# One hybrid attention and recurrent layer with a routed mixture of experts

A Trainium2 kernel in raw Bass, and a series of changes to it. Each change is traced through the code, then its result is given.

The kernel normalises 264 tokens, runs attention and a gated linear recurrence, and then sends each token to four of 32 experts. Rows are grouped in items of up to 64: one item per expert and up to 16 overflow items, whose number is read at run time from `ovi`. For each item the sync engine streams weights into the 12 slots of `ring`, gpsimd gathers rows of `xn_d` into `xg` and scatter-adds `y_sb` into the outputs, and the tensor engine runs the gate/up and down matmuls. The scalar and vector engines apply the activation between the two, and the vector engine applies the row weights after the down matmuls. Each engine runs its own program, and only hand-placed semaphore waits, counted by the item index `q` in the item loops, order one engine or DMA against another.

## The inputs

The reference program's inputs, by name, type and shape:

~~~text
x_prompt: float32 [1, 256, 1024]
x_sample: float32 [8, 1, 1024]
cache_k: float32 [1, 8, 128, 2, 64]
cache_v: float32 [1, 8, 128, 2, 64]
state_conv: float32 [1, 8, 3, 512]
state_h: float32 [1, 8, 512]
g_mix_norm: float32 [1, 1024]
w_in: float32 [1, 1024, 1792]
g_q_norm: float32 [1, 64]
g_k_norm: float32 [1, 64]
attn_sinks: float32 [1, 8]
conv_w: float32 [1, 4, 512]
conv_b: float32 [1, 512]
w_lru_a: float32 [1, 8, 64, 64]
b_lru_a: float32 [1, 8, 64]
w_lru_x: float32 [1, 8, 64, 64]
b_lru_x: float32 [1, 8, 64]
lru_lambda: float32 [1, 512]
g_attn_out: float32 [1, 512]
g_rnn_out: float32 [1, 512]
w_out: float32 [1, 1024, 1024]
g_ffn_norm: float32 [1, 1024]
w_router: float32 [1, 1024, 32]
b_router: float32 [1, 32]
w_gate_up: float32 [1, 32, 1024, 2048]
b_gate_up: float32 [1, 32, 2048]
w_down: float32 [1, 32, 1024, 1024]
b_down: float32 [1, 32, 1024]
~~~

## The kernel

This version passes the check below. Parts that the changes do not touch are left out, as marked.

~~~python
from contextlib import ExitStack
import concourse.bass as bass
from concourse import mybir
F32 = mybir.dt.float32
I32 = mybir.dt.int32
U32 = mybir.dt.uint32
ALU = mybir.AluOpType
ACT = mybir.ActivationFunctionType
AX = mybir.AxisListType.X
P = 128
D = 1024
KT = D // P
NP_ = 256
NS = 8
T = NP_ + NS
TT = 88
NT = T // TT
HD = 64
NC = 4
DG = 512
E = 32
TK = 4
FF = 1024
D_IN = 1792
CAP = 64
N_OVER = 16
ITEMS = E + N_OVER + 1
SLOTS = 12
BIG = 1 << 20
EPS = 1e-6
SCALE = HD ** -0.5
LRU_C = 8.0
LIMIT = 7.0
ALPHA = 1.702
CONST_SIZES = [("ident", 128), ("blk64", 128), ("mean512", 128), ("rot", 128), ("cos", T), ("sin", T),
               ("mask", 256), ("iota", E), ("tri", TT), ("ones", TT), ("diag", NS), ("sel", 6 * 64)]
COFF = {}
# ... lines 38 to 41 left out
NCONST = _at
R_CONV, R_H0, R_CW, R_CB, R_BA, R_BX, R_LAM, R_GR, R_GA, N_VROWS = 0, 24, 32, 36, 37, 38, 39, 40, 41, 42
def hybrid_layer(nc, a, o, scratch):
    ctx = ExitStack()
    with ctx:
        def sb(name, shape, dt=F32):
            return ctx.enter_context(nc.sbuf_tensor(name, shape, dt))
        def sem(name):
            return ctx.enter_context(nc.semaphore(name))
# ... lines 51 to 56 left out
        vT = sb("vT", [P, T])
        xe = sb("xe", [P, NC, 3 + NP_])
        xs = sb("xs", [P, NC, NS])
        yT = sb("yT", [P, NC, T])
        xc = sb("xc", [P, NC, T])
        bd = sb("bd", [P, 2, NC, P])
        vec = sb("vec", [P, NC, N_VROWS])
        vgq = sb("vgq", [P, 2])
        small = sb("small", [P, 64])
        smx = sb("smx", [P, 4, 16])
        kv_new = sb("kv_new", [P, 3, P])
        meta = sb("meta", [P, ITEMS, 4], I32)
        pay = sb("pay", [TT, NT * TK, 4], I32)
        rowi = sb("rowi", [TT, NT * TK], I32)
# ... lines 71 to 74 left out
        sink_s = sb("sink_s", [64, 1])
        qbd = sb("qbd", [P, NS, 8])
        ps = ctx.enter_context(nc.psum_tensor("ps", [P, 8, 512], F32))
        def cc(name, p0=0, p1=P):
            return con[p0:p1, COFF[name][0]:COFF[name][1]]
# ... lines 80 to 82 left out
        def tail(n0, *shape):
            n = shape[0] * shape[1]
            base = KT * D + n0
            return regA[:, base:base + n].rearrange("p (c t) -> p c t", c=shape[0])
# ... lines 87 to 118 left out
        oT = hT_t[:, 1024:2080].rearrange("p (c t) -> p c t", c=NC)
        bdf = bd[:, :, :, :].rearrange("p a c n -> p (a c n)")
        s_sb = bdf[0:64, 0:129]
        s_nT = bdf[:, 136:200]
# ... lines 123 to 134 left out
        s_empty = sem("table_emptied")
        s_zero = sem("zeroed")
        s_dve, s_act, s_pool = sem("dve_step"), sem("act_step"), sem("pool_step")
        names = ("ss_x", "ms_x", "rstd_x", "hrow", "ht_tr", "ht_cp", "ht_cp2", "vec_tr", "vec_cp", "proj", "proj_cp",
# ... lines 139 to 144 left out
        S = {n: sem(n) for n in names}
        s_kout, s_xnd, s_tab, s_meta, s_base, s_stout = map(
            sem, ("kv_stored", "xn_stored", "table_scattered", "meta_landed", "base_stored", "states_stored"))
        m_used, m_gu, m_g, m_sig, m_act, m_atr, m_aT, m_y, m_ysb, m_xtr, m_xT = map(
            sem, ("slot_used", "gateup_done", "g_done", "sigmoid_done", "act_done", "act_transposed", "actT_copied",
                  "down_done", "y_scaled", "x_transposed", "xT_copied"))
        m_bgu, m_bdn, m_gix, m_six, m_xg, m_sp, m_ss = map(
            sem, ("gu_bias_landed", "dn_bias_landed", "gather_index_set", "scatter_index_set", "x_gathered",
                  "prompt_added", "sample_added"))
# ... lines 154 to 159 left out
        def counter():
            n = {}
            def up(s, k=1):
                n[s.name] = n.get(s.name, 0) + k
                return n[s.name]
            return up
        @block.sync
        def _(sp):
# ... lines 168 to 171 left out
            sp.dma_start(x_row[NP_ - 2 * TT:TT, 2, :], xsm).then_inc(s_x, 16)
            sp.dma_start(con[:, :], a["const"][:, :]).then_inc(s_con, 16)
            for j, c0 in enumerate((768, 1024, 0, 256, 512, 1280, 1536)):
                sp.dma_start(w_in[:, :, c0:c0 + 256],
                             a["w_in"][0, :, c0:c0 + 256].rearrange("(k p) n -> p k n", p=P)).then_inc(s_win[j], 16)
            def load_slot(s, e):
                if s < KT:
                    src = w_gu[bass.ds(e * D + s * P, P), :]
                    dst = ring[:, s, :]
                else:
                    src = w_dn[bass.ds(e * FF + (s - KT) * 2 * P, 2 * P), :].rearrange("(t p) n -> p t n", p=P)
                    dst = ring[:, s, :].rearrange("p (t n) -> p t n", t=2)
                sp.dma_start(dst, src).then_inc(s_slot[s], 16)
            for s in range(KT):
                load_slot(s, 0)
            sp.wait_ge(S["proj"], 14)
            for g in range(2):
                sp.dma_start(w_out[64 * g:64 * g + 64, 0:NC, :],
                             a["w_out"][0, 256 * g:256 * g + 256, :].rearrange("(c d) n -> d c n", d=HD)
                             ).then_inc(s_wout, 16)
            sp.dma_start(w_out[:, NC:KT, :],
                         a["w_out"][0, DG:D, :].rearrange("(c p) n -> p c n", p=P)).then_inc(s_wout, 16)
            sp.wait_ge(S["pv"], 2)
            sp.dma_start(gf_bc, a["g_ffn_norm"].to_broadcast([TT, D])).then_inc(s_gf, 16)
            sp.wait_ge(S["xmid"], 2 * NT)
            yp = o["y_prompt"].rearrange("b t d -> (b t) d")
            sp.dma_start(yp[0:2 * TT, :].rearrange("(i p) d -> p i d", p=TT), x_row[0:TT, 0:2, :]).then_inc(s_base, 16)
            sp.dma_start(yp[2 * TT:NP_, :], x_row[0:NP_ - 2 * TT, 2, :]).then_inc(s_base, 16)
            sp.dma_start(o["y_sample"].rearrange("b t d -> (b t) d"), x_row[NP_ - 2 * TT:TT, 2, :]
                         ).then_inc(s_base, 16)
            sp.wait_ge(S["xn"], NT)
            sp.dma_start(xn_d[:, :].rearrange("(i p) d -> p i d", p=TT), h_row[:, :, :]).then_inc(s_xnd, 16)
            sp.wait_ge(s_xnd, 16)
            sp.wait_ge(s_stout, 16 * 4)
            sp.wait_ge(S["xnt_tr"], KT)
            for s in range(KT, SLOTS):
                load_slot(s, 0)
            sp.wait_ge(s_tab, 16 * NT * TK)
            for g in range(2):
                sp.dma_start(meta[64 * g:64 * g + 64, :, :],
                             tab_d[:, :].rearrange("(p i) f -> p i f", p=CAP)).then_inc(s_meta, 16)
            def load_item(q, e):
                for s in range(SLOTS):
                    sp.wait_ge(m_used, q * SLOTS - (SLOTS - 1 - s))
                    load_slot(s, e)
            with sp.Fori(1, E) as q:
                load_item(q, q)
            sp.wait_ge(S["ovd"], 1)
            n_over = sp.value_load(ovi[0:1, 0:1], min_val=0, max_val=N_OVER)
            with sp.If(n_over > 0):
                with sp.Fori(0, n_over) as m:
                    e = sp.value_load(ovi[0:1, bass.ds(m + 1, 1)], min_val=0, max_val=E - 1)
                    load_item(m + E, e)
            sp.wait_ge(s_base, 48)
            sp.wait_ge(s_kout, 16 * 7)
            sp.wait_ge(s_stout, 16 * 4)
        @block.gpsimd
        def _(pool):
            for t in (xe[:, :, 0:3], bd[:, :, :, :], qbd[:, :, :]):
                pool.memset(t, 0).then_inc(s_zero, 1)
            pool.wait_ge(s_zero, 2)
            for n, w in enumerate((a["w_lru_a"], a["w_lru_x"])):
                for j in range(2):
                    pool.dma_start(bd[64 * j:64 * j + 64, n, :, 64 * j:64 * j + 64],
                                   w[0].rearrange("(c j) i o -> j i c o", j=2)[j]).then_inc(s_bd, 16)
            pool.dma_start(kc[:, :, :], a["cache_k"][0].rearrange("b w k d -> w b (k d)")).then_inc(s_kc, 16)
            pool.dma_start(vc[:, :, :], a["cache_v"][0].rearrange("b w k d -> w b (k d)")).then_inc(s_vc, 16)
            pool.dma_start(wr[:, :, :], a["w_router"][0].rearrange("(k p) n -> p k n", p=P)).then_inc(s_misc, 16)
            pool.dma_start(brt[:, :], a["b_router"].to_broadcast([TT, E])).then_inc(s_misc, 16)
            pool.dma_start(sink_p[:, :], a["attn_sinks"].to_broadcast([P, 8])).then_inc(s_misc, 16)
            for b in range(NS):
                pool.dma_start(sink_s[8 * b:8 * b + 8, :],
                               a["attn_sinks"].rearrange("l h -> h l")).then_inc(s_misc, 16)
            pool.dma_start(pay[:, :, 0:3], a["slots"][:, :].rearrange("p (s f) -> p s f", f=3)).then_inc(s_misc, 16)
            pool.dma_start(tab_d[:, :], a["empty"][:, :]).then_inc(s_empty, 16)
            for name in "kv":
                pool.dma_start(o[f"new_{name}_sample"][0, :, 0:127].rearrange("b w k d -> b (w k d)"),
                               a[f"cache_{name}"][0, :, 1:128].rearrange("b w k d -> b (w k d)")
                               ).then_inc(s_kout, 16)
            pool.dma_start(o["new_conv_sample"][0, :, 0:2, :].rearrange("b j c -> b (j c)"),
                           a["state_conv"][0, :, 1:3, :].rearrange("b j c -> b (j c)")).then_inc(s_kout, 16)
            pool.wait_ge(S["v_cp"], 1)
            pool.dma_start(o["new_v_prompt"][0, 0].rearrange("w k d -> w (k d)"), kv_new[:, 1, :]).then_inc(s_kout, 16)
            pool.dma_start(o["new_v_sample"][0, :, 127].rearrange("b k d -> b (k d)"),
                           kv_new[0:NS, 2, :]).then_inc(s_kout, 16)
            pool.wait_ge(S["krow_cp"], 1)
            pool.dma_start(o["new_k_prompt"][0, 0].rearrange("w k d -> w (k d)"), k_rows[:, 0, :]).then_inc(s_kout, 16)
            pool.dma_start(o["new_k_sample"][0, :, 127].rearrange("b k d -> b (k d)"),
                           k_rows[0:NS, 1, :]).then_inc(s_kout, 16)
            pool.wait_ge(S["outp"], 2 * NT)
            for n, t in enumerate((b_gu, b_dn, xg)):
                pool.memset(t, 0.0).then_inc(s_zero, 1)
            pool.wait_ge(S["rows"], 1)
            pool.wait_ge(S["pay_g"], 1)
            pool.wait_ge(s_empty, 16)
            for s in range(NT * TK):
                pool.indirect_dma_start(tab_d[:, :],
                                        bass.IndirectOffsetOnAxis(ap=rowi[:, s:s + 1].bitcast(U32), axis=0),
                                        pay[:, s, :], None, bounds_check=CAP * ITEMS - 1,
                                        oob_is_err=False).then_inc(s_tab, 16)
            def gather(q):
                pool.tensor_copy(gix[0:CAP, :], meta[0:CAP, bass.ds(q, 1), 0]).then_inc(m_gix, 1)
                pool.wait_ge(m_gix, q + 1)
                pool.wait_ge(s_xnd, 16)
                pool.indirect_dma_start(xg, None, xn_d[:, :],
                                        bass.IndirectOffsetOnAxis(ap=gix[0:CAP, 0:1].bitcast(U32), axis=0),
                                        bounds_check=T - 1, oob_is_err=False).then_inc(m_xg, 16)
            pool.wait_ge(S["metaok"], 1)
            pool.wait_ge(s_zero, 6)
            gather(0)
            halves_p = o["y_prompt"].rearrange("b t (h d) -> (b t h) d", h=2)
            halves_s = o["y_sample"].rearrange("b t (h d) -> (b t h) d", h=2)
            def item(q):
                pool.wait_ge(m_sp, 16 * q)
                pool.wait_ge(m_ss, 16 * q)
                pool.tensor_copy(six, meta[:, bass.ds(q, 1), 1:3].rearrange("p a f -> p (a f)")).then_inc(m_six, 1)
                pool.wait_ge(m_xg, 16 * q + 16)
                pool.wait_ge(m_xtr, q + 1)
                gather(q + 1)
                pool.wait_ge(m_six, q + 1)
                pool.wait_ge(m_ysb, q + 1)
                pool.wait_ge(s_base, 48)
                pool.indirect_dma_start(halves_p, bass.IndirectOffsetOnAxis(ap=six[:, 0:1].bitcast(U32), axis=0),
                                        y_sb, None, bounds_check=2 * NP_ - 1, oob_is_err=False,
                                        compute_op=ALU.add).then_inc(m_sp, 16)
                pool.indirect_dma_start(halves_s, bass.IndirectOffsetOnAxis(ap=six[:, 1:2].bitcast(U32), axis=0),
                                        y_sb, None, bounds_check=2 * NS - 1, oob_is_err=False,
                                        compute_op=ALU.add).then_inc(m_ss, 16)
            with pool.Fori(0, E) as q:
                item(q)
            n_over = pool.value_load(ovi[0:1, 0:1], min_val=0, max_val=N_OVER)
            with pool.If(n_over > 0):
                with pool.Fori(0, n_over) as m:
                    item(m + E)
            pool.wait_ge(m_sp, 16 * E + 16 * n_over)
            pool.wait_ge(m_ss, 16 * E + 16 * n_over)
            pool.wait_ge(m_xg, 16 * E + 16 + 16 * n_over)
        @block.scalar
        def _(act):
            up = counter()
            def then(ins, name=None):
                s = S[name] if name else s_act
                n = up(s)
                ins.then_inc(s, 1)
                act.wait_ge(s, n)
            r = v1
            act.dma_start(r[R_CONV:R_CONV + 24, :], a["state_conv"][0].rearrange("b j c -> (b j) c")
                          ).then_inc(s_vrow, 16)
            act.dma_start(r[R_H0:R_H0 + NS, :], a["state_h"][0]).then_inc(s_vrow, 16)
            act.dma_start(r[R_CW:R_CW + 4, :], a["conv_w"][0]).then_inc(s_vrow, 16)
            act.dma_start(r[R_CB:R_CB + 1, :], a["conv_b"]).then_inc(s_vrow, 16)
            act.dma_start(r[R_BA:R_BA + 1, :], a["b_lru_a"].rearrange("l n c -> l (n c)")).then_inc(s_vrow, 16)
            act.dma_start(r[R_BX:R_BX + 1, :], a["b_lru_x"].rearrange("l n c -> l (n c)")).then_inc(s_vrow, 16)
            act.dma_start(r[R_LAM:R_LAM + 1, :], a["lru_lambda"]).then_inc(s_vrow, 16)
            act.dma_start(r[R_GR:R_GR + 1, :], a["g_rnn_out"]).then_inc(s_vrow, 16)
            for g in range(2):
                act.dma_start(r[R_GA:R_GA + 1, :].rearrange("p (c g d) -> p g c d", g=2, d=HD)[:, g],
                              a["g_attn_out"].rearrange("l (g c d) -> l g c d", g=2, d=HD)[:, g]
                              ).then_inc(s_vrow, 16)
                for n, w in enumerate((a["g_q_norm"], a["g_k_norm"])):
                    act.dma_start(v2[n:n + 1, 64 * g:64 * g + 64], w).then_inc(s_vrow, 16)
            act.dma_start(g_bc, a["g_mix_norm"].to_broadcast([TT, D])).then_inc(s_gm, 16)
            act.wait_ge(s_x, 48)
            for i in range(NT):
                then(act.activation(h_row[:, i, :], x_row[0:TT, i, :], ACT.Square,
                                    accum_out=small[0:TT, i:i + 1]), "ss_x")
            act.wait_ge(S["ms_x"], 1)
            then(act.activation(small[0:TT, 8:11], small[0:TT, 4:7], ACT.Sqrt), "rstd_x")
            act.wait_ge(S["vec_tr"], 1)
# ... lines 341 to 347 left out
            for n in range(14):
                act.wait_ge(S["proj"], n + 1)
                src = ps[:, n % 4, 0:T]
                if n < 4:
                    if n == 0:
                        act.wait_ge(s_zero, 1)
                    then(act.activation(xs[:, n, :], src[:, NP_:T], ACT.Copy))
                    then(act.activation(xe[:, n, 3:3 + NP_], src[:, 0:NP_], ACT.Copy), "proj_cp")
                elif n < 8:
                    for h in (2 * (n - 4), 2 * (n - 4) + 1):
# ... lines 358 to 419 left out
            then(act.activation(st[0:NS, 2, :], ps[0:NS, 2, :], ACT.Copy), "st_cp")
            act.dma_start(o["new_h_prompt"][0], st[0:1, 0, :]).then_inc(s_stout, 16)
            act.dma_start(o["new_h_sample"][0], st[1:9, 0, :]).then_inc(s_stout, 16)
            act.dma_start(o["new_conv_prompt"][0, 0], st[0:3, 1, :]).then_inc(s_stout, 16)
            act.dma_start(o["new_conv_sample"][0, :, 2], st[0:NS, 2, :]).then_inc(s_stout, 16)
            for i in range(NT):
                act.wait_ge(S["xmid"], 2 * i + 2)
                if i == 0:
                    act.wait_ge(S["mixed"], 2)
                then(act.activation(h_row[:, i, :], x_row[0:TT, i, :], ACT.Square,
                                    accum_out=small[0:TT, 36 + i:37 + i]), "ss_f")
            act.wait_ge(S["ms_f"], 1)
            then(act.activation(small[0:TT, 40:43], small[0:TT, 40:43], ACT.Sqrt), "rstd_f")
            for kt in range(1, KT, 2):
                act.wait_ge(S["xnt_tr"], kt + 1)
                then(act.activation(hT[:, kt, :], ps[:, kt % 4, 0:T], ACT.Copy), "xnt_cp")
            act.wait_ge(S["topd"], 1)
            then(act.activation(rt[:, 48:60], rt[:, 48:60], ACT.Exp), "tope")
            def copy_x(q):
                act.wait_ge(m_xtr, q + 1)
                act.activation(xT[:, :, :], ps[:, 0, :].rearrange("p (k t) -> p k t", k=KT),
                               ACT.Copy).then_inc(m_xT, 1)
            def item(q):
                act.wait_ge(m_g, q + 1)
                act.activation(sig_sb, g_sb, ACT.Sigmoid, scale=ALPHA).then_inc(m_sig, 1)
                copy_x(q + 1)
                act.wait_ge(m_atr, q + 1)
                act.activation(actT[:, :, :], ps[:, 3, :].rearrange("p (j t) -> p j t", j=4),
                               ACT.Copy).then_inc(m_aT, 1)
            def bias_gu(q, e):
                act.dma_start(b_gu[0:4, :], bgu_v[bass.ds(e * 4, 4), :]).then_inc(m_bgu, 16)
            def bias_dn(q, e):
                act.dma_start(b_dn[0:2, :], bdn_v[bass.ds(e * 2, 2), :]).then_inc(m_bdn, 16)
            act.wait_ge(s_zero, 6)
            bias_gu(0, 0)
            bias_dn(0, 0)
            copy_x(0)
            def step(q, e_next):
                item(q)
                bias_gu(q + 1, e_next)
                act.wait_ge(m_y, q + 1)
                bias_dn(q + 1, e_next)
            with act.Fori(0, E - 1) as q:
                step(q, q + 1)
            act.wait_ge(S["ovd"], 1)
            n_over = act.value_load(ovi[0:1, 0:1], min_val=0, max_val=N_OVER)
            item(E - 1)
            with act.If(n_over > 0):
                with act.Fori(0, n_over) as m:
                    e = act.value_load(ovi[0:1, bass.ds(m + 1, 1)], min_val=0, max_val=E - 1)
                    bias_gu(m + E, e)
                    act.wait_ge(m_y, m + E)
                    bias_dn(m + E, e)
                    item(m + E)
        @block.vector
        def _(dve):
            up = counter()
            def then(ins, name=None):
                s = S[name] if name else s_dve
                n = up(s)
                ins.then_inc(s, 1)
                dve.wait_ge(s, n)
            def inv(dst, src, scale):
                then(dve.tensor_scalar(dst, src, scale, EPS, ALU.mult, ALU.add))
            dve.wait_ge(S["ss_x"], NT)
            inv(small[0:TT, 4:7], small[0:TT, 0:3], 1.0 / D)
            then(dve.reciprocal(small[0:TT, 4:7], small[0:TT, 4:7]), "ms_x")
# ... lines 487 to 514 left out
            for c in range(NC):
                dve.wait_ge(S["proj_cp"], c + 1)
                for out, tap in ((xc[:, c, 0:NP_], lambda j: xe[:, c, j:j + NP_]),
                                 (xc[:, c, NP_:T], lambda j: vec[:, c, R_CONV + j:R_CONV + 24:3] if j < 3
                                  else xs[:, c, :])):
# ... lines 520 to 538 left out
            then(dve.tensor_tensor(qk[:, :, :], qk[:, :, :], sq[:, :, :], ALU.add), "roped")
            dve.wait_ge(s_zero, 3)
            for g in range(2):
                then(dve.tensor_copy(qbd[64 * g:64 * g + 64, :, 4 * g:4 * g + 4].rearrange("p b c -> p c b"),
                                     qk[64 * g:64 * g + 64, 0:4, NP_:T]), "qbd_r")
            dve.wait_ge(S["av"], NC)
# ... lines 545 to 666 left out
            then(dve.tensor_scalar(cch, posk, float(CAP), None, ALU.is_ge))
            for j in range(2, -(-T // CAP)):
                then(dve.scalar_tensor_tensor(out=ext, in0=cnt, scalar=float(CAP * j), in1=ext,
                                              op0=ALU.is_gt, op1=ALU.add))
                then(dve.scalar_tensor_tensor(out=cch, in0=posk, scalar=float(CAP * j), in1=cch,
                                              op0=ALU.is_ge, op1=ALU.add))
            then(dve.tensor_tensor_scan(incl, ext, ext, 0.0, ALU.add, ALU.bypass))
            then(dve.scalar_tensor_tensor(out=bm, in0=incl, scalar=float(E - 1), in1=ext,
                                          op0=ALU.add, op1=ALU.subtract))
            then(dve.tensor_tensor(bm, bm, cc("iota", 0, TT), ALU.subtract))
            then(dve.tensor_tensor(ohv, ohv, bm[:, None, :].to_broadcast([TT, n12, E]), ALU.mult))
            then(dve.tensor_reduce(bk, ohv, AX, ALU.add))
            then(dve.scalar_tensor_tensor(out=bk, in0=cch, scalar=1.0, in1=bk, op0=ALU.is_ge, op1=ALU.mult))
            then(dve.tensor_tensor(bk, bk, ixf, ALU.add))
            then(dve.tensor_tensor(bk, bk, cch, ALU.add))
            then(dve.scalar_tensor_tensor(out=row, in0=cch, scalar=-float(CAP), in1=posk, op0=ALU.mult, op1=ALU.add))
            then(dve.scalar_tensor_tensor(out=row, in0=row, scalar=float(ITEMS), in1=bk, op0=ALU.mult, op1=ALU.add))
            then(dve.tensor_copy(rowi[:, :], row), "rows")
            le = oh[0:1, 0:N_OVER * 16]
            ov = rt[0:1, 0:1 + N_OVER]
            for h in range(2):
                lev = oh[0:1, 0:8 * E].rearrange("p (m e) -> p m e", e=E)
                then(dve.tensor_tensor(lev, incl[0:1, None, :].to_broadcast([1, 8, E]),
                                       cc("iota", 0, 1)[:, 8 * h:8 * h + 8, None].to_broadcast([1, 8, E]), ALU.is_le))
                then(dve.tensor_reduce(ov[:, 1 + 8 * h:9 + 8 * h], lev, AX, ALU.add))
            then(dve.tensor_copy(ov[:, 0:1], incl[0:1, E - 1:E]))
            then(dve.tensor_scalar(ov[:, 1:], ov[:, 1:], float(E - 1), None, ALU.min))
            then(dve.tensor_copy(ovi[:, :], ov), "ovd")
            dve.wait_ge(s_meta, 32)
            then(dve.tensor_scalar(meta[64:128, :, 1:3], meta[64:128, :, 1:3], 1, None, ALU.add), "metaok")
            def item(q):
                gu = ps[:, 1:3, :].rearrange("p n c -> p (n c)")
                dve.wait_ge(m_gu, q + 1)
                dve.wait_ge(m_sig, q)
                dve.tensor_scalar(g_sb, gu[:, 0::2], LIMIT, None, ALU.min).then_inc(m_g, 1)
                dve.tensor_scalar(up_sb, gu[:, 1::2], LIMIT, -LIMIT, ALU.min, ALU.max).then_inc(s_dve, 1)
                dve.wait_ge(m_g, q + 1)
                dve.wait_ge(s_dve, 2 * q + (base + 1))
                dve.scalar_tensor_tensor(out=up_sb, in0=up_sb, scalar=1.0, in1=g_sb,
                                         op0=ALU.add, op1=ALU.mult).then_inc(s_dve, 1)
                dve.wait_ge(s_dve, 2 * q + (base + 2))
                dve.wait_ge(m_sig, q + 1)
                dve.tensor_tensor(act_sb, up_sb, sig_sb, ALU.mult).then_inc(m_act, 1)
                dve.wait_ge(m_y, q + 1)
                dve.wait_ge(m_sp, 16 * q)
                dve.wait_ge(m_ss, 16 * q)
                dve.tensor_scalar(y_sb, ps[:, 4, :], meta[:, bass.ds(q, 1), 3].bitcast(F32), None,
                                  ALU.mult).then_inc(m_ysb, 1)
            base = up(s_dve, 0)
            with dve.Fori(0, E) as q:
                item(q)
            n_over = dve.value_load(ovi[0:1, 0:1], min_val=0, max_val=N_OVER)
            with dve.If(n_over > 0):
                with dve.Fori(0, n_over) as m:
                    item(m + E)
        @block.tensor
        def _(pe):
            def transpose(out, in_, k):
                return pe.transpose(out, in_, ident[0:k, 0:k])
            pe.wait_ge(s_con, 16)
            pe.wait_ge(s_vrow, 16 * 14)
            for c in range(NC):
                transpose(ps[:, 6, c * N_VROWS:(c + 1) * N_VROWS], v1[:, P * c:P * c + P], N_VROWS)
            transpose(ps[:, 6, 200:202], v2, 2).then_inc(S["vec_tr"], 1)
            pe.wait_ge(S["hrow"], NT)
            for kt in range(KT):
                if kt >= 4:
                    pe.wait_ge(S["ht_cp"] if kt % 2 else S["ht_cp2"], (kt - 4) // 2 + 1)
                for i in range(NT):
                    mm = transpose(ps[:, kt % 4, TT * i:TT * i + TT], h_row[:, i, P * kt:P * kt + P], TT)
                mm.then_inc(S["ht_tr"], 1)
            pe.wait_ge(S["ht_cp"], 4)
            pe.wait_ge(S["ht_cp2"], 4)
            lhs = [w_in[:, :, 768 + P * c:768 + P * c + P] for c in range(NC)]
            lhs += [w_in[:, :, P * c:P * c + P] for c in range(NC + 2)]
            lhs += [w_in[:, :, 1280 + P * c:1280 + P * c + P] for c in range(NC)]
            loads = {0: [0], 2: [1], 4: [2], 6: [3], 8: [4], 10: [5], 12: [6]}
            for n in range(14):
                for j in loads.get(n, []):
# ... lines 746 to 767 left out
            for n in range(2 * NC):
                if n >= 3:
                    pe.wait_ge(S["gate_s"], n - 2)
                pe.matmul(ps[:, n % 3, 0:T], bd[:, n % 2, n // 2, :], xc[:, n // 2, :],
                          start=True, stop=True).then_inc(S["gate"], 1)
            pe.wait_ge(S["ivqk"], 1)
# ... lines 774 to 787 left out
            pe.wait_ge(S["qbd_r"], 2)
            pe.matmul(ps[0:64, 7, 0:NS], qbd[:, :, :].rearrange("p b h -> p (b h)"), qk[:, 4, NP_:T],
                      start=True, stop=True)
            for b in range(NS):
                mm = pe.matmul(ps[:, 6, 8 * b:8 * b + 8], kcT[:, b, :], qbd[:, b, :], start=True, stop=True)
            mm.then_inc(S["sc_t"], 1)
            transpose(ps[:, 7, 256:384], qk[:, 4, P:NP_], P)
# ... lines 795 to 826 left out
            for c in range(NC):
                transpose(ps[0:9, 0, P * c:P * c + P], hs[:, c, NP_ - 1:T], P)
                transpose(ps[0:3, 1, P * c:P * c + P], xe[:, c, NP_:NP_ + 3], P)
                mm = transpose(ps[0:NS, 2, P * c:P * c + P], xs[:, c, :], P)
            mm.then_inc(S["st_tr"], 1)
# ... lines 832 to 864 left out
                for j in range(min(i + 1, NT)):
                    mm = pe.matmul(ps[0:TT, 6, E * i:E * i + E], cc("tri" if i == j else "ones", 0, TT), msk[:, j, :],
                                   start=(j == 0), stop=(j == min(i, NT - 1)))
            mm.then_inc(S["posd"], 1)
            def x_transposes(q):
                pe.wait_ge(m_xg, 16 * q + 16)
                pe.wait_ge(s_con, 16)
                for kt in range(KT):
                    mm = transpose(ps[:, 0, CAP * kt:CAP * kt + CAP], xg[:, P * kt:P * kt + P], CAP)
                mm.then_inc(m_xtr, 1)
            sel = cc("sel").rearrange("p (j m) -> p j m", j=6)
            def item(q):
                pe.wait_ge(m_xT, q + 1)
                for kt in range(KT):
                    pe.wait_ge(s_slot[kt], 16 * q + 16)
                    for n in range(2):
                        for h in range(2):
                            mm = pe.matmul(ps[64 * h:64 * h + 64, 1 + n, :], xT[:, kt, :],
                                           ring[:, kt, 1024 * h + 512 * n:1024 * h + 512 * n + 512],
                                           start=(kt == 0), stop=False)
                    mm.then_inc(m_used, 1)
                pe.wait_ge(m_bgu, 16 * q + 16)
                for n in range(2):
                    for h in range(2):
                        mm = pe.matmul(ps[64 * h:64 * h + 64, 1 + n, :], sel[:, 2 * h + n, :], b_gu,
                                       start=False, stop=True)
                mm.then_inc(m_gu, 1)
                x_transposes(q + 1)
                pe.wait_ge(m_act, q + 1)
                for j in range(4):
                    mm = transpose(ps[:, 3, P * j:P * j + P], act_sb[:, P * j:P * j + P], P)
                mm.then_inc(m_atr, 1)
                pe.wait_ge(m_aT, q + 1)
                pe.wait_ge(m_ysb, q)
                for s in range(4):
                    pe.wait_ge(s_slot[KT + s], 16 * q + 16)
                    for t in range(2):
                        h, j = divmod(2 * s + t, 4)
                        for n in range(2):
                            mm = pe.matmul(ps[64 * n:64 * n + 64, 4, :], actT[:, j, 64 * h:64 * h + 64],
                                           ring[:, KT + s, 1024 * t + 512 * n:1024 * t + 512 * n + 512],
                                           start=(s == 0 and t == 0), stop=False)
                    mm.then_inc(m_used, 1)
                pe.wait_ge(m_bdn, 16 * q + 16)
                for n in range(2):
                    mm = pe.matmul(ps[64 * n:64 * n + 64, 4, :], sel[:, n, :], b_dn, start=False, stop=True)
                mm.then_inc(m_y, 1)
            x_transposes(0)
            with pe.Fori(0, E) as q:
                item(q)
            pe.wait_ge(S["ovd"], 1)
            n_over = pe.value_load(ovi[0:1, 0:1], min_val=0, max_val=N_OVER)
            with pe.If(n_over > 0):
                with pe.Fori(0, n_over) as m:
                    item(m + E)
def constants(np):
    c = {n: np.zeros((P, w), np.float32) for n, w in CONST_SIZES}
    i = np.arange(P)
    c["ident"][i, i] = 1
    c["blk64"][:] = (i[:, None] // HD == i[None, :] // HD) / np.float32(HD)
    c["mean512"][:] = 1.0 / DG
    for g in (0, HD):
        for d in range(8):
            c["rot"][g + d + 8, g + d] = -1
            c["rot"][g + d, g + d + 8] = 1
    pos = np.concatenate([np.arange(NP_), np.full(NS, 1024)]).astype(np.float32)
    inv_f = np.float32(500000.0) ** (-np.arange(0, 16, 2, dtype=np.float32) / np.float32(16))
# ... lines 932 to 952 left out
_INS = ["x_prompt", "x_sample", "cache_k", "cache_v", "state_conv", "state_h", "g_mix_norm", "w_in", "g_q_norm",
# ... lines 954 to 956 left out
_OUTS = [("y_prompt", (1, 256, 1024)), ("y_sample", (8, 1, 1024)),
# ... lines 958 to 961 left out
def kernel(**inputs):
# ... lines 963 to 970 left out
    for name, v in given.items():
        arrays[f"in_{name}_dram"] = v
        a[name] = nc.dram_tensor(f"in_{name}_dram", v.shape, _mybir.dt.from_np(v.dtype), kind="ExternalInput").ap()
    for name, shape in _OUTS:
        o[name] = nc.dram_tensor(f"out_{name}_dram", shape, _mybir.dt.float32, kind="ExternalOutput").ap()
    scratch = {"xn": nc.dram_tensor("xn_dram", (T, D), _mybir.dt.float32, kind="Internal").ap(),
               "table": nc.dram_tensor("table_dram", (CAP * ITEMS, 4), _mybir.dt.int32, kind="Internal").ap()}
# ... lines 978 to 981 left out
~~~

## The check

Each version is built for the chip and then run in the instruction-level simulator with its race detector on. The run must end, and the outputs must be finite and agree with the reference within bounds. A version can fail by a data race (a PSUM bank conflict among them), a semaphore race, a deadlock, NaN or inf, wrong values, a read of memory that it has not written, or a refusal by the build. The simulator fills memory that was never written with NaN and refuses most reads of bytes that still belong to an earlier tile.

## Change 1, to the kernel above

~~~diff
--- before.py
+++ after.py
@@ -282,8 +282,6 @@
             halves_p = o["y_prompt"].rearrange("b t (h d) -> (b t h) d", h=2)
             halves_s = o["y_sample"].rearrange("b t (h d) -> (b t h) d", h=2)
             def item(q):
-                pool.wait_ge(m_sp, 16 * q)
-                pool.wait_ge(m_ss, 16 * q)
                 pool.tensor_copy(six, meta[:, bass.ds(q, 1), 1:3].rearrange("p a f -> p (a f)")).then_inc(m_six, 1)
                 pool.wait_ge(m_xg, 16 * q + 16)
                 pool.wait_ge(m_xtr, q + 1)
@@ -297,14 +295,14 @@
                 pool.indirect_dma_start(halves_s, bass.IndirectOffsetOnAxis(ap=six[:, 1:2].bitcast(U32), axis=0),
                                         y_sb, None, bounds_check=2 * NS - 1, oob_is_err=False,
                                         compute_op=ALU.add).then_inc(m_ss, 16)
+                pool.wait_ge(m_sp, 16 * q + 16)
+                pool.wait_ge(m_ss, 16 * q + 16)
             with pool.Fori(0, E) as q:
                 item(q)
             n_over = pool.value_load(ovi[0:1, 0:1], min_val=0, max_val=N_OVER)
             with pool.If(n_over > 0):
                 with pool.Fori(0, n_over) as m:
                     item(m + E)
-            pool.wait_ge(m_sp, 16 * E + 16 * n_over)
-            pool.wait_ge(m_ss, 16 * E + 16 * n_over)
             pool.wait_ge(m_xg, 16 * E + 16 + 16 * n_over)
         @block.scalar
         def _(act):
@@ -697,7 +695,6 @@
             def item(q):
                 gu = ps[:, 1:3, :].rearrange("p n c -> p (n c)")
                 dve.wait_ge(m_gu, q + 1)
-                dve.wait_ge(m_sig, q)
                 dve.tensor_scalar(g_sb, gu[:, 0::2], LIMIT, None, ALU.min).then_inc(m_g, 1)
                 dve.tensor_scalar(up_sb, gu[:, 1::2], LIMIT, -LIMIT, ALU.min, ALU.max).then_inc(s_dve, 1)
                 dve.wait_ge(m_g, q + 1)
~~~

The change moves gpsimd's waits on `m_sp` and `m_ss` from the head of `item` to its end, removes the two after the loops, and drops the vector engine's `m_sig` wait at the head of its `item`. Two things are to be checked: whether each sigmoid has read `g_sb` before the next write of it, and whether both scatter-adds finish before `six` is rewritten or the kernel ends.

The vector engine writes `g_sb` once per item. Its reader on the scalar engine, `act.activation(sig_sb, g_sb, ACT.Sigmoid, scale=ALPHA)`, adds 1 to `m_sig` on completion. Before writing `act_sb`, the vector engine still executes `dve.wait_ge(m_sig, q + 1)`. In item `q - 1` that line asks for `q`, the very value the dropped line asked for at the head of item `q`. For item 0 the dropped line asked for 0. Item 31 leaves `m_sig` at 32 or more, so `item(m + E)` starts equally covered.

One scatter-add per item adds 16 to `m_sp`, the other 16 to `m_ss`. Item `q` now ends on both at `16 * q + 16`, which equals the old head wait of item `q + 1`, and the copy into `six` follows it. One DMA per semaphore is in flight, so the count identifies it. The last item has index `E + n_over - 1`; its closing waits ask for 16 times `E + n_over`, the value that each of the two removed final lines asked for.

Verdict: it passes the check.

Result: the version passed the check.

## Change 2, on top of change 1

~~~diff
--- before.py
+++ after.py
@@ -705,8 +705,7 @@
                 dve.wait_ge(m_sig, q + 1)
                 dve.tensor_tensor(act_sb, up_sb, sig_sb, ALU.mult).then_inc(m_act, 1)
                 dve.wait_ge(m_y, q + 1)
-                dve.wait_ge(m_sp, 16 * q)
-                dve.wait_ge(m_ss, 16 * q)
+                dve.wait_ge(m_six, q + 1)
                 dve.tensor_scalar(y_sb, ps[:, 4, :], meta[:, bass.ds(q, 1), 3].bitcast(F32), None,
                                   ALU.mult).then_inc(m_ysb, 1)
             base = up(s_dve, 0)
@@ -892,7 +891,6 @@
                     mm = transpose(ps[:, 3, P * j:P * j + P], act_sb[:, P * j:P * j + P], P)
                 mm.then_inc(m_atr, 1)
                 pe.wait_ge(m_aT, q + 1)
-                pe.wait_ge(m_ysb, q)
                 for s in range(4):
                     pe.wait_ge(s_slot[KT + s], 16 * q + 16)
                     for t in range(2):
~~~

The change makes the vector engine wait on `m_six` instead of `m_sp` and `m_ss` before it writes `y_sb`, and removes the tensor engine's wait on `m_ysb`. Two things are to be checked: whether `m_six` at `q + 1` implies that the previous item's scatter-adds have read `y_sb`, and whether `ps[:, 4, :]` has been read before the next item's down matmuls write it.

On gpsimd, the `then_inc(m_six, 1)` of item `q` belongs to the copy into `six` at the head of that item. In the version it starts from, item `q - 1` ends with waits for `m_sp` and `m_ss` at `16 * q`, so gpsimd issues this copy only after both earlier scatter-adds have completed, and with them their reads of `y_sb`. `m_six` at `q + 1` carries that fact to the vector engine. The copy precedes gpsimd's own wait on `m_ysb`, so no circle arises. Item 0 has no earlier scatter-add.

The reader of `ps[:, 4, :]` in item `q - 1` is the write of `y_sb`, which raises `m_ysb` to `q`. Before the down matmuls of item `q`, the tensor engine calls `x_transposes(q + 1)`, which waits for `m_xg` at `16 * q + 32`. Only `gather(q + 1)` brings it there. gpsimd issues that gather in item `q`, after passing `pool.wait_ge(m_ysb, q + 1)` in item `q - 1`, that is `m_ysb` at `q`. The bank has been read before it is written.

Verdict: it passes the check.

Result: the version passed the check.

## Change 3, on top of change 2

~~~diff
--- before.py
+++ after.py
@@ -295,8 +295,6 @@
                 pool.indirect_dma_start(halves_s, bass.IndirectOffsetOnAxis(ap=six[:, 1:2].bitcast(U32), axis=0),
                                         y_sb, None, bounds_check=2 * NS - 1, oob_is_err=False,
                                         compute_op=ALU.add).then_inc(m_ss, 16)
-                pool.wait_ge(m_sp, 16 * q + 16)
-                pool.wait_ge(m_ss, 16 * q + 16)
             with pool.Fori(0, E) as q:
                 item(q)
             n_over = pool.value_load(ovi[0:1, 0:1], min_val=0, max_val=N_OVER)
~~~

The change removes the waits on `m_sp` and `m_ss` at the end of gpsimd's `item`. Two things are to be checked: whether the previous item's scatter-adds have finished with `six` and `y_sb` before either buffer is rewritten, and whether successive scatter-adds into `halves_p` and `halves_s` are ordered against each other and complete before the kernel ends.

Item 0 on gpsimd ends by issuing two scatter-adds. Both read `y_sb`; the first takes its indices from `six[:, 0:1]`, the second from `six[:, 1:2]`. They bring `m_sp` and `m_ss` to 16 only when they complete. With the two lines gone, the next instruction is item 1's `pool.tensor_copy(six, ...)`, and gpsimd reaches it with `m_sp` required at nothing above 0. The Trainium skill's DMA page makes the completion semaphore the ordering a kernel author has; that a DMA has been issued does not show that its reads are over. The copy can replace `six` while the prompt scatter-add of item 0 is still reading it, a data race on `six`.

The vector engine's wait for `m_six` at 2 is met by that same unguarded copy. The second write of `y_sb` comes after the copy.

Item 1 accumulates without a wait of its own on `m_sp` or `m_ss`, and after the last item the only wait left in gpsimd's program is the one on `m_xg`.

Verdict: it fails with a data race.

Result: the version failed with a data race.

~~~text
RaceCondition: Single-core race (core 0)
WRITE(regA) without proper synchronization with prior op READ(regA) that updates prompt_added to 16, but this WRITE only waited on prompt_added >= 0.
Prior Instruction I-491 :  PL DMACopy out=[dt.float32@out_y_prompt_dram_set:[[512, 512], [1, 512]]] in=[dt.float32@regA_set+5120:[[14336, 128], [1, 512]], dt.uint32@regA_set+5634:[[14336, 128], [1, 1]], R[Pool_val_511_489]] queue=qPoolDynamic mode=Copy oob_is_err=False cce_op=AluOpType.add single_packet=False ant_dge_precooked=False  update:S[prompt_added]+=16
Current Instruction I-455 :  PL TensorCopy out=[dt.int32@regA_set+5634:[[14336, 128], [1, 2]]] in=[dt.int32@meta_set:R[Pool_tmp_462][[196, 128], [1, 2]]]  update:S[scatter_index_set]++1
~~~

## Change 4, to the kernel above

~~~diff
--- before.py
+++ after.py
@@ -272,7 +272,6 @@
             def gather(q):
                 pool.tensor_copy(gix[0:CAP, :], meta[0:CAP, bass.ds(q, 1), 0]).then_inc(m_gix, 1)
                 pool.wait_ge(m_gix, q + 1)
-                pool.wait_ge(s_xnd, 16)
                 pool.indirect_dma_start(xg, None, xn_d[:, :],
                                         bass.IndirectOffsetOnAxis(ap=gix[0:CAP, 0:1].bitcast(U32), axis=0),
                                         bounds_check=T - 1, oob_is_err=False).then_inc(m_xg, 16)
~~~

The change removes the wait on `s_xnd` from `gather`, which reads `xn_d` by indirect DMA into `xg`. Two things are to be checked: whether the store of `h_row` into `xn_d` is ordered before the read in `gather(0)` by the waits that remain, and whether each `gather(q + 1)` inside `item` is ordered after that store as well.

The sync engine issues the store of `h_row` into `xn_d` with `.then_inc(s_xnd, 16)` and then waits for `s_xnd` at 16 itself. Further down the same program it issues the two DMAs that fill `meta`, each adding 16 to `s_meta`. Neither can be issued before the store has completed. The vector engine runs `dve.wait_ge(s_meta, 32)`, which needs both DMAs, and then raises `metaok` with its update of `meta[64:128, :, 1:3]`. gpsimd executes `pool.wait_ge(S["metaok"], 1)` immediately before `pool.wait_ge(s_zero, 6)` and `gather(0)`. The chain from `s_xnd` through `s_meta` and `metaok` therefore puts the finished store ahead of the first read of `xn_d`.

Each `gather(q + 1)` is called from `item`, and both the `E` loop and the overflow loop stand after that `metaok` wait in gpsimd's program. The store is made once, outside any loop, so one passage of the chain covers every later gather, with indices up to `E + n_over`. The removed line asked only for what gpsimd had already inherited.

Verdict: it passes the check.

Result: the version passed the check.

## Change 5, to the kernel above

~~~diff
--- before.py
+++ after.py
@@ -697,7 +697,6 @@
             def item(q):
                 gu = ps[:, 1:3, :].rearrange("p n c -> p (n c)")
                 dve.wait_ge(m_gu, q + 1)
-                dve.wait_ge(m_sig, q)
                 dve.tensor_scalar(g_sb, gu[:, 0::2], LIMIT, None, ALU.min).then_inc(m_g, 1)
                 dve.tensor_scalar(up_sb, gu[:, 1::2], LIMIT, -LIMIT, ALU.min, ALU.max).then_inc(s_dve, 1)
                 dve.wait_ge(m_g, q + 1)
@@ -708,8 +707,7 @@
                 dve.wait_ge(m_sig, q + 1)
                 dve.tensor_tensor(act_sb, up_sb, sig_sb, ALU.mult).then_inc(m_act, 1)
                 dve.wait_ge(m_y, q + 1)
-                dve.wait_ge(m_sp, 16 * q)
-                dve.wait_ge(m_ss, 16 * q)
+                dve.wait_ge(m_six, q + 1)
                 dve.tensor_scalar(y_sb, ps[:, 4, :], meta[:, bass.ds(q, 1), 3].bitcast(F32), None,
                                   ALU.mult).then_inc(m_ysb, 1)
             base = up(s_dve, 0)
~~~

The change drops the vector engine's `m_sig` wait at the head of `item` and replaces its waits on `m_sp` and `m_ss` before the write of `y_sb` with one on `m_six`. Two things are to be checked: whether `m_six` at `q + 1` implies that the previous item's scatter-adds have read `y_sb`, and whether the previous sigmoid has read `g_sb` before it is rewritten.

gpsimd starts item `q` with `pool.wait_ge(m_sp, 16 * q)` and `pool.wait_ge(m_ss, 16 * q)`, and only then issues the copy into `six` that raises `m_six` to `q + 1`. Each scatter-add contributes 16 on completion, so `16 * q` on both covers items 0 to `q - 1`. When the vector engine sees `m_six` at `q + 1`, the previous reads of `y_sb` are over, which is all that its two replaced waits asked. The copy stands ahead of gpsimd's wait on `m_ysb`, so the vector engine is not waiting for its own product. The overflow loop calls `item(m + E)` on both engines, with the same indices.

The sigmoid of item `q - 1` reads `g_sb` and raises `m_sig` to `q`. In that same item the vector engine executes `dve.wait_ge(m_sig, q + 1)` before it writes `act_sb`, which for index `q - 1` is `m_sig` at `q`. It therefore enters item `q` with that read finished. Item 0 needed only 0.

Verdict: it passes the check.

Result: the version passed the check.

## Change 6, to the kernel above

~~~diff
--- before.py
+++ after.py
@@ -895,7 +895,6 @@
                     mm = transpose(ps[:, 3, P * j:P * j + P], act_sb[:, P * j:P * j + P], P)
                 mm.then_inc(m_atr, 1)
                 pe.wait_ge(m_aT, q + 1)
-                pe.wait_ge(m_ysb, q)
                 for s in range(4):
                     pe.wait_ge(s_slot[KT + s], 16 * q + 16)
                     for t in range(2):
~~~

The change removes the tensor engine's wait on `m_ysb` ahead of the down matmuls in `item`. Two things are to be checked: whether the vector engine has finished reading `ps[:, 4, :]` for the previous item before the first down matmul writes that bank, and whether the same order holds from the last item of the `E` loop into the first `item(m + E)`.

The vector engine reads `ps[:, 4, :]` of item `q - 1` while writing `y_sb`, and raises `m_ysb` to `q` on completion. In item `q` the tensor engine calls `x_transposes(q + 1)` between the gate/up matmuls and the down matmuls, and that waits for `m_xg` at `16 * q + 32`. Gather `n` brings `m_xg` to `16 * n + 16`, with one gather in flight, so the value needs `gather(q + 1)`. gpsimd issues that gather in its item `q`, after finishing item `q - 1`, which contains `pool.wait_ge(m_ysb, q + 1)`, there `m_ysb` at `q`. The tensor engine thus inherits the bound of the removed line before its first write of the bank. For item 0 that line asked for 0.

At the hand-over the first overflow item has index 32. Its `x_transposes(33)` waits for `m_xg` at 544, reached by `gather(33)`, which gpsimd issues in item 32. Item 31 came before it and waited for `m_ysb` at 32, so the last read of the `E` loop is covered.

Verdict: it passes the check.

Result: the version passed the check.
